# A change to a kernel

A Trainium2 kernel in raw Bass. Each change is traced through the code before it is run; then its result is given, and at the end why.

## The inputs

From the reference program:

~~~python
D_MODEL = 1024
BATCH = 1
SEQ = 256
DEPTH = 2
EPS = 1e-6
NEG_INF = -1e30
ROPE_BASE = 10000.0
MEM_LEN = 256
N_BRANCH = 3
RET_HEADS = 4
RET_QK_DIM = 128
RET_V_DIM = 128
RET_CHUNK = 128
MLA_HEADS = 8
MLA_NOPE_DIM = 64
MLA_ROPE_DIM = 32
MLA_V_DIM = 64
MLA_Q_RANK = 256
MLA_KV_RANK = 128
MLA_BLOCK = 128
SWA_HEADS = 8
SWA_KV_HEADS = 2
SWA_HEAD_DIM = 64
SWA_WINDOW = 128
REL_BUCKETS = 32
REL_MAX_DIST = 128
XA_HEADS = 4
XA_HEAD_DIM = 128
PEER_HEADS = 8
PEER_N_KEYS = 128
PEER_N_EXPERTS = PEER_N_KEYS * PEER_N_KEYS
PEER_D_KEY = 128
PEER_TOPK = 16
PEER_TOKEN_BLOCK = 128
IN_SPLITS = (
    RET_HEADS * RET_QK_DIM, RET_HEADS * RET_QK_DIM, RET_HEADS * RET_V_DIM, RET_HEADS * RET_V_DIM,
    MLA_Q_RANK, MLA_KV_RANK, MLA_ROPE_DIM,
    SWA_HEADS * SWA_HEAD_DIM, SWA_KV_HEADS * SWA_HEAD_DIM, SWA_KV_HEADS * SWA_HEAD_DIM,
    N_BRANCH * D_MODEL,
)
W_IN_COLS = sum(IN_SPLITS)
kernel_name = "hybrid_ret_mla_swa_peer_trunk"
~~~

The reference program's inputs, by name, type and shape:

~~~text
x: float32 [1, 256, 1024]
mem: float32 [1, 256, 1024]
rel_bias: float32 [32, 8]
g_mix: float32 [2, 1024]
w_in: float32 [2, 1024, 6304]
mla_q_norm: float32 [2, 256]
w_mla_qb: float32 [2, 256, 768]
mla_kv_norm: float32 [2, 128]
w_mla_kvb: float32 [2, 128, 1024]
swa_sinks: float32 [2, 8]
w_branch_ret: float32 [2, 512, 1024]
w_branch_mla: float32 [2, 512, 1024]
w_branch_swa: float32 [2, 512, 1024]
w_out: float32 [2, 1024, 1024]
g_xattn: float32 [2, 1024]
g_mem: float32 [2, 1024]
w_xq: float32 [2, 1024, 512]
w_xkv: float32 [2, 1024, 1024]
w_xo: float32 [2, 512, 1024]
g_ffn: float32 [2, 1024]
w_peer_query: float32 [2, 1024, 1024]
peer_sub_keys: float32 [2, 8, 2, 128, 64]
peer_u: float32 [2, 16384, 1024]
peer_v: float32 [2, 16384, 1024]
g_final: float32 [1024]
~~~

## The kernel

This version passes the check below. Parts that the changes do not touch are left out, as marked.

~~~python
from contextlib import ExitStack
import numpy as np
import concourse.bass as bass
from concourse import mybir
F32 = mybir.dt.float32
F32R = mybir.dt.float32r
U32 = mybir.dt.uint32
ALU = mybir.AluOpType
ACT = mybir.ActivationFunctionType
AXX = mybir.AxisListType.X
P = 128
D = 1024
DC = D // P
SEQ = 256
NT = SEQ // P
# ... lines 16 to 19 left out
MH, NOPE, ROPE, MV = 8, 64, 32, 64
# ... lines 21 to 24 left out
PH, TOPK, NK = 8, 16, 128
SLOTS = 4
# ... lines 27 to 37 left out
MIX_TILES = _tiles()
assert MIX_TILES % SLOTS == 0 and NK % SLOTS == 0
ROUNDS = (MIX_TILES + 2 * NK) // SLOTS
U_ROUND0 = MIX_TILES // SLOTS
V_ROUND0 = U_ROUND0 + NK // SLOTS
U_ROUNDS = NK // SLOTS
# ... lines 44 to 86 left out
        for half in range(2):
# ... lines 88 to 111 left out
    for step in mix_steps():
# ... lines 113 to 117 left out
def _xa_jobs():
# ... lines 119 to 121 left out
    for step in xa_steps():
# ... lines 123 to 127 left out
    for t in range(NT):
        for half in range(2):
            job("x2", t, half)
    for i in range(8):
        job("pq", i)
    for t in range(NT):
        for pair in range(PH // 2):
            for half in range(2):
                job("ps", t, pair, half)
# ... lines 137 to 143 left out
             ("rq", "rk", "rv", "sv", "qa", "kva", "kr", "sq", "sk", "rg", "gate", "xk", "xv", "xq", "pq")}
TILE_ENDS |= {("qb", 3): TILES["qb", 0], ("qb", 7): TILES["qb", 1], ("mv", 1): TILES["kvb", 0],
              ("wo", 3): TILES["wo", 7], ("xo", 3): TILES["xo", 3], ("ps", NT - 1, PH // 2 - 1, 1): TILES["keys", 0]}
# ... lines 147 to 153 stand in the diff
BANK_JOBS = [len(range(b, NJOBS, JOB_BANKS)) for b in range(JOB_BANKS)]
G_MIX, G_XA, G_MEM, G_FFN, G_Q, G_KV, SINKS = 0, 8, 16, 24, 32, 34, 35
NVEC = 43
# ... lines 157 to 160 left out
class Signal:
    def __init__(self, sem, per_layer, by=1, base=0):
        self.sem, self.per_layer, self.by, self.base = sem, per_layer, by, base
    def after(self, layer, events):
        return self.sem, (layer * self.per_layer + events) * self.by + self.base
def trunk(nc, mix_w, u_t, v_t, vecs, consts, tables, g_final, x_in, mem_in, out):
    ctx = ExitStack()
    with ctx:
        def sb(name, shape, dt=F32):
            return ctx.enter_context(nc.sbuf_tensor(name, shape, dt))
        def sig(name, per_layer=1, by=1, base=0):
            return Signal(ctx.enter_context(nc.semaphore(name)), per_layer, by, base)
        arena = sb("arena", [P, NK * SEQ])
        ring = sb("ring", [P, SLOTS, D])
        hi = sb("table_hi", [P, 2, D], F32R)
        lo = sb("table_lo", [P, 2, D], F32R)
        h_hi = sb("h_hi", [P, DC, SEQ], F32R)
        h_lo = sb("h_lo", [P, DC, SEQ], F32R)
        w_hi = sb("w_hi", [P, 2, SEQ], F32R)
        w_lo = sb("w_lo", [P, 2, SEQ], F32R)
        x = sb("x", [P, NT, D])
        hT = sb("hT", [P, DC, SEQ])
        chosen = sb("chosen", [P, 3, NT, P])
        cst = sb("cst", [P, NCONST])
        vec = sb("vec", [P, NVEC])
        stat = sb("stat", [P, 64])
        negmax = sb("negmax", [P, len(UNITS)])
        sums = sb("sums", [P, len(UNITS)])
        sinkexp = sb("sinkexp", [P, 2, 8])
        rden = sb("rden", [P, 2, 8])
# ... lines 191 to 197 stand in the diff
            a = flat[:, where[0]:where[0] + n]
            where[0] += n
            if len(dims) == 2:
# ... lines 201 to 204 left out
        gates = part(3 * DC * SEQ, 3 * DC, SEQ)
        xn = flat[:, 0:2 * D].rearrange("p (t d) -> p t d", t=NT)
        junk = flat[:, 2 * D:3 * D].rearrange("p (t d) -> p t d", t=NT)
        rsq = flat[:, 0:D].rearrange("p (t d) -> p t d", t=NT)
        gfin = flat[:, 3 * D:4 * D]
        mem = part(2 * D, NT, D)
        merged = mem.rearrange("p t d -> p (t d)").rearrange("p (c s) -> p c s", c=DC)
        memT = part(2 * D, DC, SEQ)
# ... lines 213 to 215 left out
        at_q = where[0]
# ... lines 217 to 219 left out
        at_v = where[0]
# ... lines 221 to 229 left out
        at_sw = where[0]
# ... lines 231 to 239 left out
        probT = part(2 * SEQ, 2, SEQ)
        retT = part(2 * 384, 2, 384)
        assert where[0] <= NK * SEQ, where[0]
# ... lines 243 to 250 stand in the diff
        onehot = part(PH * 256, PH * TOPK, TOPK)
        top = part(NT * PH * 2 * TOPK, NT * PH * 2, TOPK)
        topf = part(NT * PH * 2 * TOPK, NT * PH * 2, TOPK)
# ... lines 254 to 257 left out
        posf = part(2 * NT * PH * TOPK, 2 * NT, PH * TOPK)
        bestmax = part(NT * PH).unsqueeze(2)
        bestsum = part(NT * PH)
# ... lines 261 to 268 stand in the diff
        perm96 = cst[0:MQK, C_PERM96:C_PERM96 + MQK]
        iota = cst[:, C_IOTA:C_IOTA + P]
        cos, sin = tab[:, T_COS:T_COS + SEQ], tab[:, T_SIN:T_SIN + SEQ]
# ... lines 272 to 275 left out
        bank = [ctx.enter_context(nc.psum_tensor(f"bank{b}", [P, 512], F32))[:, :] for b in range(8)]
        slot_full = [sig(f"slot_full{s}", ROUNDS, 16) for s in range(SLOTS)]
        slot_done = [sig(f"slot_done{s}", ROUNDS, base=1) for s in range(SLOTS)]
        job_full = sig("job_full", len(PLAIN_JOBS))
        job_stored = [sig(f"job_stored{b}", BANK_JOBS[b], base=1) for b in range(JOB_BANKS)]
# ... lines 281 to 323 left out
        peer_added = sig("peer_added", 4, base=1)
# ... lines 325 to 332 left out
        pos_split, pos_float = sig("pos_split"), sig("pos_float")
        onehot_ready, picked, index_ready = (sig(n, 2 * NT) for n in ("onehot_ready", "picked", "index_ready"))
        best_shift, best_exp, best_sum, best_rsum, choice_made = (
# ... lines 336 to 349 stand in the diff
            sig(n) for n in ("f_sq", "f_ms", "f_root", "f_rstd", "f_scaled", "f_ready", "gf_loaded", "stored"))
        def settle(eng):
            eng.sem_inc(settled.sem, 1)
        def start(eng, *signals):
            for signal in signals:
                eng.sem_inc(signal.sem, 1)
        def tile(name, i=0):
            return ring[:, TILES[name, i] % SLOTS, :]
        def loaded(layer, name, i=0):
            n = TILES[name, i]
            return slot_full[n % SLOTS].after(layer, n // SLOTS + 1)
        def bank_of(*name):
            return bank[JOBS[name] % JOB_BANKS]
        def bank_free(layer, *name):
            k = JOBS[name]
            return job_stored[k % JOB_BANKS].after(layer, k // JOB_BANKS)
        def ends(*name):
            if name in TILE_ENDS:
                return slot_done[TILE_ENDS[name] % SLOTS].sem, 1
            return job_full.sem, 1
        def full(layer, *name):
            if name in TILE_ENDS:
                n = TILE_ENDS[name]
                return slot_done[n % SLOTS].after(layer, n // SLOTS + 1)
            return job_full.after(layer, PLAIN_JOBS[name] + 1)
        def stores(*name):
            return job_stored[JOBS[name] % JOB_BANKS].sem, 1
        def in_sbuf(layer, *name):
            k = JOBS[name]
            return job_stored[k % JOB_BANKS].after(layer, k // JOB_BANKS + 1)
# ... lines 380 to 388 stand in the diff
                with sp.Fori(0, U_ROUND0) as r:
                    for s in range(SLOTS):
                        sp.wait_ge(*slot_done[s].after(layer, r))
                        sp.dma_start(ring[:, s, :], mix_w[layer, r * SLOTS + s]).then_inc(slot_full[s].sem, 16)
                for table, first in ((u_t, U_ROUND0), (v_t, V_ROUND0)):
                    with sp.Fori(0, U_ROUNDS) as r:
                        for s in range(SLOTS):
                            sp.wait_ge(*slot_done[s].after(layer, r + first))
                            sp.dma_start(ring[:, s, :], table[layer, r * SLOTS + s]).then_inc(slot_full[s].sem, 16)
            sp.wait_ge(f_ready.sem, 1)
            sp.dma_start(out, xn).then_inc(stored.sem, 16)
            sp.wait_ge(stored.sem, 16)
        @block.gpsimd
        def _(pool):
            pool.wait_ge(cst_loaded.sem, 16)
            with pool.Fori(0, DEPTH) as layer:
                pool.wait_ge(*peer_added.after(layer, 0))
# ... lines 406 to 408 left out
                for i in range(2):
                    pool.wait_ge(*loaded(layer, "bias", i))
                    w = tile("bias", i)
                    settle(pool)
                    pool.tensor_copy(bias[:, 4 * i:4 * i + 4, :], w.rearrange("p (h s) -> p h s", h=4)) \
                        .then_inc(slot_done[TILES["bias", i] % SLOTS].sem, 1)
                for i in range(2):
                    pool.wait_ge(*slot_done[TILES["bias", i] % SLOTS].after(layer, TILES["bias", i] // SLOTS + 1))
                pool.wait_ge(*tab_loaded.after(layer, 1))
                pool.tensor_tensor(bias, bias, window.unsqueeze(1).broadcast_to([P, 8, SEQ]), ALU.add) \
# ... lines 419 to 421 left out
                settle(pool)
                pool.tensor_copy(mk[NOPE:MQK, :, :], krr[NOPE:MQK, :].unsqueeze(1).broadcast_to([ROPE, MH, SEQ])) \
                    .then_inc(kr_spread.sem, 1)
                pool.wait_ge(*kr_spread.after(layer, 1))
# ... lines 426 to 453 stand in the diff
                                           ALU.subtract).then_inc(w_low[b].sem, 1)
            pool.wait_ge(*peer_added.after(DEPTH, 0))
            pool.dma_start(gfin, g_final).then_inc(gf_loaded.sem, 16)
        @block.tensor
        def _(pe):
            def project(layer, name, i, src, cols=P):
# ... lines 460 to 463 left out
                for c in range(DC):
                    last = pe.matmul(ps[0:cols, 0:SEQ], w[:, c * P:c * P + cols], src[:, c, :],
                                     start=(c == 0), stop=(c == DC - 1))
                last.then_inc(*ends(name, i))
            def project_tok(layer, name, i, src):
# ... lines 469 to 472 left out
                for t in range(NT):
                    for c in range(DC):
                        last = pe.matmul(ps[:, t * P:t * P + P], src[:, c, t * P:t * P + P], w[:, c * P:c * P + P],
                                         start=(c == 0), stop=(c == DC - 1))
                last.then_inc(*ends(name, i))
            def turn(layer, src, *name):
                pe.wait_ge(*bank_free(layer, *name))
                ps = bank_of(*name)
                for k, s in enumerate(src):
                    last = pe.transpose(ps[:, k * P:k * P + P], s, ident)
                last.then_inc(*ends(*name))
            def turn_norm(layer, name, order):
                src = mem if name == "mem" else xn
                for t in range(NT):
                    pe.wait_ge(*normed.after(layer, 2 * order + t + 1))
                    for half in range(2):
                        turn(layer, [src[:, t, c * P:c * P + P] for c in range(4 * half, 4 * half + 4)], name, t, half)
# ... lines 490 to 499 left out
            def open_scores(layer, u):
                if u < 2:
                    pe.wait_ge(*peer_added.after(layer, 0))
# ... lines 503 to 583 left out
            def product4(layer, name, tiles, src):
                for i in range(4):
                    pe.wait_ge(*bank_free(layer, name, i))
                for n in range(tiles):
                    pe.wait_ge(*loaded(layer, name, n))
                    w = tile(name, n)
                    for i in range(4):
                        t, half = i // 2, i % 2
# ... lines 592 to 595 left out
                    if n < tiles - 1:
                        last.then_inc(slot_done[TILES[name, n] % SLOTS].sem, 1)
            pe.wait_ge(cst_loaded.sem, 16)
            with pe.Fori(0, DEPTH) as layer:
# ... lines 600 to 707 left out
                for t in range(NT):
                    for pair in range(PH // 2):
                        for p in range(2):
                            pe.wait_ge(*bank_free(layer, "ps", t, pair, p))
                            ps = bank_of("ps", t, pair, p)
                            for k in range(2):
                                h = 2 * pair + k
                                last = pe.matmul(ps[:, k * NK:k * NK + NK], pq[64 * p:64 * p + 64, h, t * P:t * P + P],
                                                 w[64 * p:64 * p + 64, h * NK:h * NK + NK], start=True, stop=True)
# ... lines 717 to 733 stand in the diff
                pe.wait_ge(*in_sbuf(layer, "ps", NT - 1, PH // 2 - 1, 1))
                for a in range(3):
# ... lines 736 to 772 stand in the diff
                act.wait_ge(*full(layer, *name))
                act.activation(dst, src, func).then_inc(*stores(*name))
            def square_sums(layer, src, junk, order, col):
# ... lines 776 to 780 left out
            def both(name, i, cols=P):
# ... lines 782 to 789 left out
            def ret_store(layer, h):
                act.wait_ge(*ret_full.after(layer, h + 1))
                act.activation(ytok[:, :, h * P:h * P + P], bank[6 + h % 2][:, 0:2 * P].rearrange("p (t e) -> p t e", t=NT),
                               ACT.Copy).then_inc(ret_stored.sem, 1)
# ... lines 794 to 796 left out
            def soft(layer, step, units):
                if step in units:
# ... lines 799 to 803 left out
                    src = bank[4 + (RH + step) % 2][:, 0:keys] if kind == "xa" else sm[:, step % 2, 0:keys]
# ... lines 805 to 807 left out
                if step - 1 in units:
# ... lines 809 to 814 left out
                    act.activation(probT[:, v % 2, 0:keys], bank[6][:, 0:keys], ACT.Copy).then_inc(probT_ready.sem, 1)
# ... lines 816 to 819 left out
            with act.Fori(0, DEPTH) as layer:
                act.wait_ge(x_loaded.sem, 16)
                act.wait_ge(*peer_added.after(layer, 0))
# ... lines 823 to 886 left out
                act.activation(h_hi[:, :, :], hT[:, :, :], ACT.Copy).then_inc(h_split.sem, 1)
                for i in range(8):
                    copy_job(layer, pq[:, i, :], bank_of("pq", i)[:, 0:SEQ], "pq", i)
                for t in range(NT):
                    for pair in range(PH // 2):
                        for p in range(2):
# ... lines 893 to 923 stand in the diff
            last.then_inc(f_sq.sem, 1)
            act.wait_ge(f_ms.sem, 1)
            act.activation(stat[:, 4:6], stat[:, 2:4], ACT.Sqrt).then_inc(f_root.sem, 1)
        @block.vector
        def _(dve):
            def norm_rows(layer, src, dst, order, col):
                dve.wait_ge(*squares.after(layer, 2 * order + 2))
                dve.tensor_scalar(stat[:, col + 2:col + 4], stat[:, col:col + 2], 1.0 / D, EPS, ALU.mult, ALU.add) \
# ... lines 932 to 935 left out
                for t in range(NT):
                    dve.tensor_scalar(dst[:, t, :], src[:, t, :], stat[:, col + 6 + t:col + 7 + t], None, ALU.mult) \
                        .then_inc(normed.sem, 1)
            def gain_store(layer, name, dst, g):
                for t in range(NT):
                    for half in range(2):
                        dve.wait_ge(*full(layer, name, t, half))
                        ps = bank_of(name, t, half)
                        dve.tensor_tensor(dst[:, 4 * half:4 * half + 4, t * P:t * P + P],
                                                ps.rearrange("p (c s) -> p c s", c=4),
                                                vec[:, g + 4 * half:g + 4 * half + 4].unsqueeze(2).broadcast_to([P, 4, P]),
                                                ALU.mult).then_inc(*stores(name, t, half))
            def rope(layer, k):
# ... lines 949 to 955 left out
                dve.tensor_tensor(cosx[0:rows, b, :], raw[0:rows, b, :], c, ALU.mult).then_inc(raw_cos.sem, 1)
                dve.wait_ge(*full(layer, "rot", *name))
                ps = bank_of("rot", *name)
                dve.tensor_tensor(sinx[0:rows, b, :], ps[0:rows, 0:SEQ], s, ALU.mult).then_inc(*stores("rot", *name))
# ... lines 960 to 970 left out
            def soft(layer, step, units):
                if step in units:
# ... lines 973 to 986 left out
                    dve.scalar_tensor_tensor(out=sm[:, step % 2, 0:keys], in0=ps[:, 0:keys],
                                             scalar=(SD if kind == "swa" else MQK) ** -0.5, in1=add,
                                             op0=ALU.mult, op1=ALU.add).then_inc(masked.sem, 1)
# ... lines 990 to 1029 left out
            with dve.Fori(0, DEPTH) as layer:
                norm_rows(layer, x, xn, 0, 0)
                dve.wait_ge(*vec_loaded.after(layer, 1))
                dve.tensor_scalar(negsink, vec[:, SINKS:SINKS + 8], -1.0, None, ALU.mult).then_inc(sink_negated.sem, 1)
# ... lines 1034 to 1043 left out
                dve.tensor_scalar(stat[:, 36:38], stat[:, 32:34], 1.0 / QR, EPS, ALU.mult, ALU.add).then_inc(qk_ms.sem, 1)
                dve.tensor_scalar(stat[:, 38:40], stat[:, 34:36], 1.0 / KVR, EPS, ALU.mult, ALU.add).then_inc(qk_ms.sem, 1)
# ... lines 1046 to 1048 left out
                for t in range(NT):
                    for k, cols in enumerate((slice(0, QR), slice(QR, QR + KVR))):
                        dve.tensor_scalar(qk[:, t, cols], qk[:, t, cols], stat[:, 44 + 2 * k + t:45 + 2 * k + t], None,
                                          ALU.mult).then_inc(qk_normed.sem, 1)
                dve.wait_ge(*ret_stored.after(layer, RH))
                ys = ytok.rearrange("p t (h e) -> p t h e", h=RH)
                for t in range(NT):
                    dve.tensor_tensor(rsq[:, t, :], ytok[:, t, :], ytok[:, t, :], ALU.mult).then_inc(ret_sq.sem, 1)
# ... lines 1057 to 1061 left out
                dve.tensor_scalar(stat[:, 48:56], rsum, 1.0 / P, EPS, ALU.mult, ALU.add).then_inc(ret_ms.sem, 1)
# ... lines 1063 to 1065 left out
                for t in range(NT):
                    dve.tensor_tensor(ys[:, t], ys[:, t], rsum[:, 4 * t:4 * t + 4].unsqueeze(2).broadcast_to([P, RH, P]),
                                      ALU.mult).then_inc(ret_scaled.sem, 1)
                dve.wait_ge(*full(layer, "tqa", 0))
                ps = bank_of("tqa", 0)
                dve.tensor_tensor(qanT, ps.rearrange("p (c s) -> p c s", c=2),
                                        vec[:, G_Q:G_Q + 2].unsqueeze(2).broadcast_to([P, 2, SEQ]), ALU.mult).then_inc(*stores("tqa", 0))
                dve.wait_ge(*full(layer, "tkv", 0))
                ps = bank_of("tkv", 0)
                dve.tensor_scalar(kvanT, ps[:, 0:SEQ], vec[:, G_KV:G_KV + 1], None, ALU.mult).then_inc(*stores("tkv", 0))
# ... lines 1076 to 1081 left out
                for i in range(4):
                    dve.wait_ge(*gate_sig.after(layer, i + 1))
                    ps = bank_of("rg", i)[:, 0:NT * P].rearrange("p (t c) -> p t c", t=NT)
                    dve.tensor_tensor(rgs[:, :, i * P:i * P + P], ps, sgm, ALU.mult).then_inc(*stores("rg", i))
                dve.wait_ge(*in_sbuf(layer, "rg", 3))
                dve.wait_ge(*ret_scaled.after(layer, 2))
                for t in range(NT):
                    dve.tensor_tensor(ytok[:, t, :], ytok[:, t, :], rgs[:, t, :], ALU.mult).then_inc(ytok_ready.sem, 1)
# ... lines 1090 to 1096 left out
                for cg in range(4):
                    for br in range(3):
                        for m in range(2):
# ... lines 1100 to 1103 left out
                            if br == 0:
                                dve.tensor_tensor(merged[:, d, :], ps[:, 0:SEQ], gate, ALU.mult).then_inc(*stores("branch", cg, br, m))
                                continue
                            dve.tensor_tensor(gate, ps[:, 0:SEQ], gate, ALU.mult).then_inc(*stores("branch", cg, br, m))
# ... lines 1108 to 1122 left out
                dve.tensor_tensor(h_lo[:, :, :], hT[:, :, :], h_hi[:, :, :].bitcast(F32), ALU.subtract).then_inc(h_split.sem, 1)
# ... lines 1124 to 1185 left out
                chosen_v = chosen[:, :, :, :].rearrange("p a t (h k) -> p a t h k", h=PH)
# ... lines 1187 to 1192 left out
                dve.tensor_tensor(best, best, bestmax.broadcast_to([P, NT * PH, TOPK]), ALU.subtract) \
# ... lines 1194 to 1201 left out
                for a in range(2):
                    for t in range(NT):
                        if n:
                            dve.wait_ge(*index_ready.after(layer, n))
                        dve.tensor_tensor(onehot, posf[:, a * NT + t, :].unsqueeze(2).broadcast_to([P, PH * TOPK, TOPK]),
                                          iota[:, 0:TOPK].unsqueeze(1).broadcast_to([P, PH * TOPK, TOPK]), ALU.is_equal) \
                            .then_inc(onehot_ready.sem, 1)
                        dve.wait_ge(*onehot_ready.after(layer, n + 1))
                        dve.tensor_tensor(oh4, oh4, topf_v[:, t, :, a, :].unsqueeze(2).broadcast_to([P, PH, TOPK, TOPK]),
                                          ALU.mult).then_inc(picked.sem, 1)
                        dve.wait_ge(*picked.after(layer, n + 1))
                        dve.tensor_reduce(chosen[:, a, t, :], onehot, AXX, ALU.add).then_inc(index_ready.sem, 1)
# ... lines 1214 to 1220 left out
                dve.tensor_tensor(chosen[:, 2, :, :].rearrange("p t (h k) -> p (t h) k", h=PH), best,
                                  bestsum.unsqueeze(2).broadcast_to([P, NT * PH, TOPK]), ALU.mult).then_inc(choice_made.sem, 1)
                for a in range(3):
# ... lines 1224 to 1249 stand in the diff
            dve.wait_ge(f_sq.sem, 1)
            dve.tensor_scalar(stat[:, 2:4], stat[:, 0:2], 1.0 / D, EPS, ALU.mult, ALU.add).then_inc(f_ms.sem, 1)
            dve.wait_ge(f_root.sem, 1)
            dve.reciprocal(stat[:, 6:8], stat[:, 4:6]).then_inc(f_rstd.sem, 1)
            dve.wait_ge(f_rstd.sem, 1)
            for t in range(NT):
                last = dve.tensor_scalar(xn[:, t, :], x[:, t, :], stat[:, 6 + t:7 + t], None, ALU.mult)
# ... lines 1257 to 1259 left out
            dve.tensor_tensor(xn, xn, gfin.unsqueeze(1).broadcast_to([P, NT, D]), ALU.mult).then_inc(f_ready.sem, 1)
def constants():
# ... lines 1262 to 1264 left out
    half = ROPE // 2
    swap = np.arange(MQK)
    swap[NOPE:] = NOPE + (np.arange(ROPE) + half) % ROPE
# ... lines 1268 to 1277 left out
    c, s = angles(half)
# ... lines 1279 to 1282 left out
    for h in range(RH):
        log_gamma = np.log(1.0 - 2.0 ** (-5.0 - h))
        tab[:, T_DECAY + h * SEQ:T_DECAY + (h + 1) * SEQ] = \
            np.where(i >= j, np.exp(log_gamma * np.maximum(i - j, 0)) * P ** -0.5, 0)
    q, k = np.arange(P)[:, None], np.arange(SEQ)[None, :]
    tab[:, T_CAUSAL:T_CAUSAL + SEQ] = np.where(k <= q + P, 0, NEG)
# ... lines 1289 to 1300 left out
    def by_columns(w, name, cols=P):
# ... lines 1302 to 1357 left out
~~~

## The check

Each version is built for the chip and then run in the instruction-level simulator with its race detector on. The run must end, and the outputs must be finite and agree with the reference within bounds. A version can fail by a data race, a semaphore race, a deadlock, NaN or inf, wrong values, a read of memory that it has not written, or a refusal by the build. The simulator fills memory that was never written with NaN and refuses most reads of bytes that still belong to an earlier tile.

## Change 1, to the kernel above

~~~diff
--- before.py
+++ after.py
@@ -147,7 +147,15 @@
 TILE_ENDS |= {("branch", cg, br, 1): TILES["branch", cg * 3 + br] for cg in range(4) for br in range(3)}
 PLAIN_JOBS = {n: k for k, n in enumerate(n for n in JOB_ORDER if n not in TILE_ENDS)}
 GATE_OF = (0, 2, 1)
-TURN_ROUND = 24
+HALF = D // 2
+CHUNK = NK // 2
+CHUNK_ROUNDS = CHUNK // SLOTS
+BATCH = 512 // CHUNK
+TURN_ROUND = CHUNK_ROUNDS - 1
+EXP_ROUND = 12
+ROUNDS_BELOW = 18
+assert EXP_ROUND < TURN_ROUND <= ROUNDS_BELOW
+assert CHUNK_ROUNDS * 2 * BATCH == SEQ
 LEAST = -3.0e38
 NJOBS = len(JOB_ORDER)
 JOB_BANKS = 4
@@ -191,7 +199,8 @@
         negsink = sb("negsink", [P, 8])[:, :]
         rowm = sb("rowm", [P, 2])
         rsum = sb("rsum", [P, 8])[:, :]
-        i1col = sb("i1col", [P, 8])
+        hot1_second = sb("hot1_second", [P, BATCH, P])
+        hot2_second = sb("hot2_second", [P, BATCH, CHUNK])
         flat = arena[:, :]
         where = [0]
         def part(n, *dims):
@@ -243,8 +252,7 @@
         xk = flat[:, at_q:at_q + 4 * SEQ].rearrange("p (h s) -> p h s", h=4)
         xq = flat[:, at_q + 4 * SEQ:at_q + 8 * SEQ].rearrange("p (h s) -> p h s", h=4)
         xv = flat[:, at_v:at_v + NT * 512].rearrange("p (t s) -> p t s", t=NT)
-        FREE_ROUNDS = 18
-        where[0] = FREE_ROUNDS * SLOTS * SEQ
+        where[0] = ROUNDS_BELOW * SLOTS * SEQ
         pq = part(8 * SEQ, 8, SEQ)
         sc = part(NT * PH * 2 * NK, NT * PH * 2, NK)
         cand = part(PH * 256, PH, 256)
@@ -261,8 +269,9 @@
         assert where[0] <= NK * SEQ, where[0]
         hflat = hT[:, :, :].rearrange("p c s -> p (c s)")
         chosenT = hflat[:, 0:3 * SEQ].rearrange("p (a s) -> p a s", a=3)
-        oh1 = hflat[:, 768:768 + 512].rearrange("p (a b) -> p a b", a=4)
-        oh2 = hflat[:, 1280:1280 + 512].rearrange("p (a b) -> p a b", a=4)
+        hot1 = [hflat[:, 768:768 + BATCH * P].rearrange("p (a b) -> p a b", a=BATCH), hot1_second[:, :, :]]
+        hot2 = [chosen[:, :, :, :].rearrange("p a t n -> p (a t n)")[:, 0:BATCH * CHUNK].rearrange("p (a b) -> p a b", a=BATCH),
+                hot2_second[:, :, :]]
         pre = arena[:, :].rearrange("p (g s) -> p g s", g=NK)
         ident = cst[:, C_ID:C_ID + P]
         perm = cst[:, C_PERM:C_PERM + P]
@@ -336,14 +345,14 @@
             sig(n) for n in ("best_shift", "best_exp", "best_sum", "best_rsum", "choice_made"))
         choice_turned = sig("choice_turned", 3)
         choiceT_ready = sig("choiceT_ready", 3)
-        high_ready = [sig(f"high_ready{b}", NK) for b in range(2)]
-        pair_used = [sig(f"pair_used{b}", NK, base=1) for b in range(2)]
-        pre_stored = [sig(f"pre_stored{b}", NK // 4, base=1) for b in range(4)]
-        i1_copied = sig("i1_copied", SEQ // 8)
-        oh1_ready = [sig(f"oh1_ready{s}", SEQ // 4, base=1) for s in range(4)]
-        oh2_ready = [sig(f"oh2_ready{s}", SEQ // 4) for s in range(4)]
-        oh_used = [sig(f"oh_used{s}", SEQ // 4, base=1) for s in range(4)]
-        spread_used = [sig(f"spread_used{b}", SEQ // 8, base=1) for b in range(2)]
+        high_ready = [sig(f"high_ready{h}", NK) for h in range(4)]
+        part_used = [sig(f"part_used{h}", NK, base=1) for h in range(4)]
+        low_first = [sig(f"low_first{b}", NK) for b in range(2)]
+        pre_stored = [sig(f"pre_stored{b}", U_ROUNDS, base=1) for b in range(SLOTS)]
+        hot2_open = [sig(f"hot2_open{b}", U_ROUNDS) for b in range(2)]
+        hot_ready = [sig(f"hot_ready{b}", U_ROUNDS) for b in range(2)]
+        spread = [sig(f"spread{b}", U_ROUNDS, base=1) for b in range(2)]
+        cells_gated = [sig(f"cells_gated{b}", U_ROUNDS, base=1) for b in range(2)]
         w_high = [sig(f"w_high{b}", NK // 2) for b in range(2)]
         w_low = [sig(f"w_low{b}", NK // 2) for b in range(2)]
         f_sq, f_ms, f_root, f_rstd, f_scaled, f_ready, gf_loaded, stored = (
@@ -380,9 +389,7 @@
         block = ctx.enter_context(nc.Block())
         @block.sync
         def _(sp):
-            start(sp, *slot_done, *job_stored, peer_added, *pair_used, *pre_stored, oh1_ready[3], *oh_used, *spread_used)
-            for s in range(3):
-                start(sp, oh1_ready[s])
+            start(sp, *slot_done, *job_stored, peer_added, *part_used, *pre_stored, *spread, *cells_gated)
             sp.dma_start(cst[:, :], consts).then_inc(cst_loaded.sem, 16)
             sp.dma_start(x[:, :, :], x_in).then_inc(x_loaded.sem, 16)
             with sp.Fori(0, DEPTH) as layer:
@@ -426,28 +433,15 @@
                 settle(pool)
                 with pool.Fori(0, U_ROUNDS) as r:
                     for s in range(SLOTS):
-                        pool.wait_ge(*high_ready[s % 2].after(layer, r * 2 + s // 2 + 1))
-                        pool.tensor_tensor(lo[:, s % 2, :], ring[:, s, :], hi[:, s % 2, :].bitcast(F32),
+                        b = s % 2
+                        pool.wait_ge(*high_ready[2 * b].after(layer, r * 2 + s // 2 + 1))
+                        pool.tensor_tensor(lo[:, b, 0:HALF], ring[:, s, 0:HALF], hi[:, b, 0:HALF].bitcast(F32),
+                                           ALU.subtract).then_inc(low_first[b].sem, 1)
+                        pool.wait_ge(*high_ready[2 * b + 1].after(layer, r * 2 + s // 2 + 1))
+                        pool.tensor_tensor(lo[:, b, HALF:D], ring[:, s, HALF:D], hi[:, b, HALF:D].bitcast(F32),
                                            ALU.subtract).then_inc(slot_done[s].sem, 1)
-                pool.wait_ge(*choiceT_ready.after(layer, 3))
-                settle(pool)
-                with pool.Fori(0, SEQ // 8) as q:
-                    pool.wait_ge(*oh1_ready[3].after(layer, q * 2))
-                    settle(pool)
-                    pool.tensor_copy(i1col[:, :], chosenT[:, 0, bass.ds(q * 8, 8)]).then_inc(i1_copied.sem, 1)
-                    pool.wait_ge(*i1_copied.after(layer, q + 1))
-                    for j in range(8):
-                        pool.wait_ge(*oh_used[j % 4].after(layer, q * 2 + j // 4))
-                        settle(pool)
-                        pool.tensor_scalar(oh1[:, j % 4, :], iota, i1col[:, j:j + 1], None, ALU.is_equal) \
-                            .then_inc(oh1_ready[j % 4].sem, 1)
-                pool.wait_ge(*spread_used[1].after(layer, SEQ // 8))
-                settle(pool)
                 with pool.Fori(0, NK // 2) as r:
                     for b in range(2):
-                        pool.wait_ge(*pair_used[b].after(layer, NK // 2 + r))
-                        settle(pool)
-                        pool.tensor_copy(w_hi[:, b, :], pre[:, bass.ds(r * 2 + b, 1), :].squeeze(1)).then_inc(w_high[b].sem, 1)
                         pool.wait_ge(*w_high[b].after(layer, r + 1))
                         settle(pool)
                         pool.tensor_tensor(w_lo[:, b, :], pre[:, bass.ds(r * 2 + b, 1), :].squeeze(1), w_hi[:, b, :].bitcast(F32),
@@ -717,17 +711,31 @@
                             last.then_inc(*ends("ps", t, pair, p))
                 pe.wait_ge(*h_split.after(layer, 2))
                 settle(pe)
-                def pre_activations(r):
+                def spread_gates(chunk, q, b):
+                    step = q + chunk * CHUNK_ROUNDS
+                    pe.wait_ge(*cells_gated[b].after(layer, step))
+                    pe.wait_ge(*hot_ready[b].after(layer, step + 1))
+                    for k in range(BATCH):
+                        last = pe.matmul(bank[b][:, k * CHUNK:k * CHUNK + CHUNK], hot1[b][:, k, :], hot2[b][:, k, :],
+                                         start=True, stop=True)
+                    last.then_inc(spread[b].sem, 1)
+                def pre_activations(r, q=None):
                     for s in range(SLOTS):
                         b = s % 2
-                        pe.wait_ge(*slot_done[s].after(layer, U_ROUND0 + r + 1))
+                        if q is not None and b == 0:
+                            spread_gates(0, q, s // 2)
                         pe.wait_ge(*pre_stored[s].after(layer, r))
-                        for c in range(DC):
-                            cols = slice(c * P, c * P + P)
-                            for k, (a, h) in enumerate(((hi, h_hi), (hi, h_lo), (lo, h_hi))):
-                                last = pe.matmul(bank[4 + s][:, 0:SEQ], a[:, b, cols], h[:, c, :],
-                                                 start=(c == 0 and k == 0), stop=(c == DC - 1 and k == 2))
-                        last.then_inc(pair_used[b].sem, 1)
+                        for half in range(2):
+                            if half == 0:
+                                pe.wait_ge(*low_first[b].after(layer, r * 2 + s // 2 + 1))
+                            else:
+                                pe.wait_ge(*slot_done[s].after(layer, U_ROUND0 + r + 1))
+                            for c in range(4 * half, 4 * half + 4):
+                                cols = slice(c * P, c * P + P)
+                                for k, (a, h) in enumerate(((hi, h_hi), (hi, h_lo), (lo, h_hi))):
+                                    last = pe.matmul(bank[4 + s][:, 0:SEQ], a[:, b, cols], h[:, c, :],
+                                                     start=(c == 0 and k == 0), stop=(c == DC - 1 and k == 2))
+                            last.then_inc(part_used[2 * b + half].sem, 1)
                 with pe.Fori(0, TURN_ROUND) as r:
                     pre_activations(r)
                 pe.wait_ge(*choice_made.after(layer, 1))
@@ -736,37 +744,35 @@
                     for t in range(NT):
                         last = pe.transpose(bank[a][:, t * P:t * P + P], chosen[:, a, t, :], ident)
                     last.then_inc(choice_turned.sem, 1)
-                with pe.Fori(TURN_ROUND, U_ROUNDS) as r:
-                    pre_activations(r)
-                pe.wait_ge(*choiceT_ready.after(layer, 3))
-                settle(pe)
-                with pe.Fori(0, SEQ // 8) as q:
-                    for b in range(2):
-                        pe.wait_ge(*spread_used[b].after(layer, q))
-                        for s in range(4):
-                            pe.wait_ge(*oh1_ready[s].after(layer, q * 2 + b + 1))
-                            pe.wait_ge(*oh2_ready[s].after(layer, q * 2 + b + 1))
-                            pe.matmul(bank[b][:, s * NK:s * NK + NK], oh1[:, s, :], oh2[:, s, :], start=True, stop=True) \
-                                .then_inc(oh_used[s].sem, 1)
+                pre_activations(TURN_ROUND)
+                with pe.Fori(0, CHUNK_ROUNDS) as q:
+                    pre_activations(q + CHUNK_ROUNDS, q)
                 for s in range(4):
                     pe.wait_ge(*pre_stored[s].after(layer, U_ROUNDS))
-                def down(r, first, final):
+                def down(r, q=None, first=False, final=False):
                     for s in range(SLOTS):
                         b = s % 2
-                        pe.wait_ge(*slot_done[s].after(layer, V_ROUND0 + r + 1))
+                        if q is not None and b == 0:
+                            spread_gates(1, q, s // 2)
                         pe.wait_ge(*w_low[b].after(layer, r * 2 + s // 2 + 1))
-                        for i in range(4):
-                            t, half = i // 2, i % 2
-                            tok, cols = slice(t * P, t * P + P), slice(half * 512, half * 512 + 512)
-                            for k, (a, v) in enumerate(((w_hi, hi), (w_hi, lo), (w_lo, hi))):
-                                last = pe.matmul(bank[4 + i][:, :], a[:, b, tok], v[:, b, cols],
-                                                 start=(first and s == 0 and k == 0),
-                                                 stop=(final and s == SLOTS - 1 and k == 2))
-                        last.then_inc(pair_used[b].sem, 1)
-                down(0, True, False)
-                with pe.Fori(1, U_ROUNDS - 1) as r:
-                    down(r, False, False)
-                down(U_ROUNDS - 1, False, True)
+                        for half in range(2):
+                            if half == 0:
+                                pe.wait_ge(*low_first[b].after(layer, NK // 2 + r * 2 + s // 2 + 1))
+                            else:
+                                pe.wait_ge(*slot_done[s].after(layer, V_ROUND0 + r + 1))
+                            for t in range(NT):
+                                tok, cols = slice(t * P, t * P + P), slice(half * HALF, half * HALF + HALF)
+                                for k, (a, v) in enumerate(((w_hi, hi), (w_hi, lo), (w_lo, hi))):
+                                    last = pe.matmul(bank[4 + 2 * t + half][:, :], a[:, b, tok], v[:, b, cols],
+                                                     start=(first and s == 0 and k == 0),
+                                                     stop=(final and s == SLOTS - 1 and k == 2))
+                            last.then_inc(part_used[2 * b + half].sem, 1)
+                down(0, 0, first=True)
+                with pe.Fori(1, CHUNK_ROUNDS) as r:
+                    down(r, r)
+                with pe.Fori(CHUNK_ROUNDS, U_ROUNDS - 1) as r:
+                    down(r)
+                down(U_ROUNDS - 1, final=True)
         @block.scalar
         def _(act):
             def copy_job(layer, dst, src, *name, func=ACT.Copy):
@@ -893,31 +899,57 @@
                             j = (t * PH + 2 * pair) * 2 + p
                             copy_job(layer, sc[:, j:j + 3:2, :],
                                      bank_of("ps", t, pair, p)[:, 0:2 * NK].rearrange("p (a n) -> p a n", a=2), "ps", t, pair, p)
-                def high(first, r, s):
-                    b = s % 2
-                    act.wait_ge(*slot_full[s].after(layer, first + r + 1))
-                    act.wait_ge(*pair_used[b].after(layer, (first - U_ROUND0) * 2 + r * 2 + s // 2))
-                    act.activation(hi[:, b, :], ring[:, s, :], ACT.Copy).then_inc(high_ready[b].sem, 1)
-                def gelu(r, s):
-                    act.wait_ge(*pair_used[s % 2].after(layer, r * 2 + s // 2 + 1))
-                    act.activation(pre[:, bass.ds(r * SLOTS + s, 1), :].squeeze(1), bank[4 + s][:, 0:SEQ], ACT.Gelu) \
-                        .then_inc(pre_stored[s].sem, 1)
+                def high(r, s):
+                    for half in range(2):
+                        part, cols = 2 * (s % 2) + half, slice(half * HALF, half * HALF + HALF)
+                        if half == 0:
+                            act.wait_ge(*slot_full[s].after(layer, U_ROUND0 + r + 1))
+                        act.wait_ge(*part_used[part].after(layer, r * 2 + s // 2))
+                        act.activation(hi[:, s % 2, cols], ring[:, s, cols], ACT.Copy).then_inc(high_ready[part].sem, 1)
+                def high_ahead(r, s):
+                    high(r + (s + 2) // SLOTS, (s + 2) % SLOTS)
                 def u_round(r):
                     for s in range(SLOTS):
-                        high(U_ROUND0, r, s)
-                        if s:
-                            gelu(r, s - 1)
-                    gelu(r, SLOTS - 1)
-                with act.Fori(0, FREE_ROUNDS) as r:
+                        high_ahead(r, s)
+                        act.wait_ge(*part_used[2 * (s % 2) + 1].after(layer, r * 2 + s // 2 + 1))
+                        act.activation(pre[:, bass.ds(r * SLOTS + s, 1), :].squeeze(1), bank[4 + s][:, 0:SEQ], ACT.Gelu) \
+                            .then_inc(pre_stored[s].sem, 1)
+                def w_part(r, s):
+                    b = s % 2
+                    act.wait_ge(*part_used[2 * b + 1].after(layer, NK // 2 + r * 2 + s // 2))
+                    act.activation(w_hi[:, b, :], pre[:, bass.ds(r * SLOTS + s, 1), :].squeeze(1), ACT.Copy).then_inc(w_high[b].sem, 1)
+                def v_round(r, opens_chunk=False, final=False):
+                    for s in range(SLOTS):
+                        if final and s >= 2:
+                            break
+                        high_ahead(r + U_ROUNDS, s)
+                        if opens_chunk and s == 2:
+                            for b in range(2):
+                                act.wait_ge(*cells_gated[b].after(layer, 2 * CHUNK_ROUNDS))
+                        w_part(r + (s + 2) // SLOTS, (s + 2) % SLOTS)
+                high(0, 0)
+                high(0, 1)
+                act.preload_act_table(ACT.Gelu)
+                with act.Fori(0, EXP_ROUND) as r:
                     u_round(r)
                 act.wait_ge(*best_shift.after(layer, 1))
                 act.activation(best, best, ACT.Exp).then_inc(best_exp.sem, 1)
+                act.preload_act_table(ACT.Gelu)
+                with act.Fori(EXP_ROUND, TURN_ROUND) as r:
+                    u_round(r)
                 act.wait_ge(*choice_made.after(layer, 1))
-                with act.Fori(FREE_ROUNDS, U_ROUNDS) as r:
+                with act.Fori(TURN_ROUND, U_ROUNDS) as r:
                     u_round(r)
-                with act.Fori(0, U_ROUNDS) as r:
-                    for s in range(SLOTS):
-                        high(V_ROUND0, r, s)
+                for b in range(2):
+                    act.wait_ge(*cells_gated[b].after(layer, CHUNK_ROUNDS))
+                w_part(0, 0)
+                w_part(0, 1)
+                with act.Fori(0, CHUNK_ROUNDS - 1) as r:
+                    v_round(r)
+                v_round(CHUNK_ROUNDS - 1, opens_chunk=True)
+                with act.Fori(CHUNK_ROUNDS, U_ROUNDS - 1) as r:
+                    v_round(r)
+                v_round(U_ROUNDS - 1, final=True)
             act.wait_ge(*peer_added.after(DEPTH, 0))
             for t in range(NT):
                 last = act.activation(xn[:, t, :], x[:, t, :], ACT.Square, accum_out=stat[:, t:t + 1])
@@ -1224,26 +1256,65 @@
                     dve.wait_ge(*choice_turned.after(layer, a + 1))
                     dve.tensor_copy(chosenT[:, a, :], bank[a][:, 0:SEQ]).then_inc(choiceT_ready.sem, 1)
                 dve.wait_ge(*choiceT_ready.after(layer, 3))
-                for b in range(4):
+                def hots(chunk, q, b):
+                    step = q + chunk * CHUNK_ROUNDS
+                    toks = bass.ds(q * (2 * BATCH) + b * BATCH, BATCH)
+                    def over(a, n):
+                        return chosenT[:, a, toks].unsqueeze(2).broadcast_to([P, BATCH, n])
+                    dve.wait_ge(*spread[b].after(layer, step))
+                    dve.tensor_tensor(hot2[b], iota[:, chunk * CHUNK:chunk * CHUNK + CHUNK].unsqueeze(1)
+                                      .broadcast_to([P, BATCH, CHUNK]), over(1, CHUNK), ALU.is_equal).then_inc(hot2_open[b].sem, 1)
+                    dve.tensor_tensor(hot1[b], iota.unsqueeze(1).broadcast_to([P, BATCH, P]), over(0, P), ALU.is_equal)
+                    dve.wait_ge(*hot2_open[b].after(layer, step + 1))
+                    dve.tensor_tensor(hot2[b], hot2[b], over(2, CHUNK), ALU.mult).then_inc(hot_ready[b].sem, 1)
+                def gate_cells(chunk, q, b):
+                    dve.wait_ge(*spread[b].after(layer, q + chunk * CHUNK_ROUNDS + 1))
+                    cell = pre[:, chunk * CHUNK:chunk * CHUNK + CHUNK, bass.ds(q * (2 * BATCH) + b * BATCH, BATCH)]
+                    dve.tensor_tensor(cell, bank[b][:, :].rearrange("p (k n) -> p n k", k=BATCH), cell, ALU.mult) \
+                        .then_inc(cells_gated[b].sem, 1)
+                def v_low(r, s):
+                    b = s % 2
+                    for half in range(2):
+                        cols = slice(half * HALF, half * HALF + HALF)
+                        dve.wait_ge(*high_ready[2 * b + half].after(layer, NK // 2 + r * 2 + s // 2 + 1))
+                        last = dve.tensor_tensor(lo[:, b, cols], ring[:, s, cols], hi[:, b, cols].bitcast(F32), ALU.subtract)
+                        if half == 0:
+                            last.then_inc(low_first[b].sem, 1)
+                        else:
+                            last.then_inc(slot_done[s].sem, 1)
+                def v_lows_ahead(r, b):
+                    for s in (2 * b, 2 * b + 1):
+                        v_low(r + (s + 2) // SLOTS, (s + 2) % SLOTS)
+                hots(0, 0, 0)
+                hots(0, 0, 1)
+                for b in range(SLOTS):
+                    dve.wait_ge(*pre_stored[b].after(layer, CHUNK_ROUNDS))
+                settle(dve)
+                with dve.Fori(0, CHUNK_ROUNDS - 1) as q:
+                    for b in range(2):
+                        gate_cells(0, q, b)
+                        hots(0, q + 1, b)
+                for b in range(2):
+                    gate_cells(0, CHUNK_ROUNDS - 1, b)
+                    hots(1, 0, b)
+                for b in range(SLOTS):
                     dve.wait_ge(*pre_stored[b].after(layer, U_ROUNDS))
-                settle(dve)
-                with dve.Fori(0, SEQ // 8) as q:
+                v_low(0, 0)
+                v_low(0, 1)
+                with dve.Fori(0, CHUNK_ROUNDS - 1) as q:
                     for b in range(2):
-                        for s in range(4):
-                            dve.wait_ge(*oh_used[s].after(layer, q * 2 + b))
-                            tok = q * 8 + b * 4 + s
-                            dve.tensor_scalar(oh2[:, s, :], iota, chosenT[:, 1, bass.ds(tok, 1)], chosenT[:, 2, bass.ds(tok, 1)],
-                                              ALU.is_equal, ALU.mult).then_inc(oh2_ready[s].sem, 1)
-                        dve.wait_ge(*oh_used[3].after(layer, q * 2 + b + 1))
-                        cell = pre[:, :, bass.ds(q * 8 + b * 4, 4)]
-                        dve.tensor_tensor(cell, bank[b][:, :].rearrange("p (s n) -> p n s", s=4), cell, ALU.mult) \
-                            .then_inc(spread_used[b].sem, 1)
-                with dve.Fori(0, U_ROUNDS) as r:
-                    for s in range(SLOTS):
-                        dve.wait_ge(*high_ready[s % 2].after(layer, NK // 2 + r * 2 + s // 2 + 1))
-                        dve.tensor_tensor(lo[:, s % 2, :], ring[:, s, :], hi[:, s % 2, :].bitcast(F32), ALU.subtract) \
-                            .then_inc(slot_done[s].sem, 1)
-                dve.wait_ge(*pair_used[1].after(layer, NK))
+                        gate_cells(1, q, b)
+                        hots(1, q + 1, b)
+                        v_lows_ahead(q, b)
+                for b in range(2):
+                    gate_cells(1, CHUNK_ROUNDS - 1, b)
+                    v_lows_ahead(CHUNK_ROUNDS - 1, b)
+                with dve.Fori(CHUNK_ROUNDS, U_ROUNDS - 1) as r:
+                    for b in range(2):
+                        v_lows_ahead(r, b)
+                v_lows_ahead(U_ROUNDS - 1, 0)
+                for b in range(2):
+                    dve.wait_ge(*part_used[2 * b + 1].after(layer, NK))
                 for i in range(4):
                     xs = x[:, i // 2, (i % 2) * 512:(i % 2) * 512 + 512]
                     dve.tensor_tensor(xs, xs, bank[4 + i][:, :], ALU.add).then_inc(peer_added.sem, 1)
~~~

### Trace

**Step 1. Hunks in order.**
- Constants: HALF=512, CHUNK=64, CHUNK_ROUNDS=16, BATCH=8, TURN_ROUND 24→15, EXP_ROUND=12, ROUNDS_BELOW=18.
- SBUF: `i1col` is dropped; `hot1_second` [P,8,128] and `hot2_second` [P,8,64] are added.
- Views: `hot1[0]` on hT columns 768..1791, `hot2[0]` on the first 512 columns of `chosen`.
- Semaphores: `high_ready` and `part_used` per (buffer, half), `low_first`, `hot2_open`, `hot_ready`, `spread`, `cells_gated`; the `start` list follows.
- Pool: U low parts in halves; the one-hot loop and the `w_hi` copy go.
- PE: `spread_gates` in banks 0/1, woven into U rounds 16..31 and V rounds 0..15; `down` by halves.
- Act: `high` by halves and two slots ahead; `w_part` takes over `w_hi`; Gelu table preloads.
- DVE: `hots`, `gate_cells`, `v_low`, and new last waits.

**Step 2. Does SBUF still hold it?** Bytes per partition: arena 131072; ring 16384 (147456); hi and lo 16384 (163840); h_hi and h_lo 16384 (180224); w_hi and w_lo 4096 (184320); x 8192 (192512); hT 8192 (200704); chosen 3072 (203776). The cst views named total 128+128+96+128=480 columns, 1920 (205696). vec 172, stat 256 (206124). sinkexp and rden 128, negsink 32, rowm 8, rsum 32 (206324). The new tensors add 4096+2048, giving 212468. negmax and sums depend on `UNITS`, which is left out; 40 units would add 320, giving 212788. The Trainium skill's SBUF page gives 224−16, about 208 KiB. Next to nothing remains. `NCONST`, `UNITS` and the allocator's rounding are unseen, so a refusal remains possible but is not shown.

**Step 3. Do the semaphore totals per layer match?** `high_ready[part]`: rounds 0..63, two slots per buffer, 128=NK. Act calls `high(0,0)`, `high(0,1)`, then `u_round` 0..31 reaches (32,1), and `v_round` reaches (63,3), with `final` stopping after s=1. `part_used`: 64 in U and 64 in V. `low_first`: 64 from Pool, 64 from DVE. `hots` per b: 16 for chunk 0 (q=0 outside, 1..15 in the loop) and 16 for chunk 1, so 32=U_ROUNDS. `spread` and `cells_gated`: 16+16. Every `base=1` signal is in `start(sp, ...)`; `low_first`, `hot2_open` and `hot_ready` have base 0 and are not there. The counts agree.

**Step 4. Can two incrementers of one semaphore be confused?** `low_first[b]` and `slot_done[s]` pass from Pool to DVE. DVE's first V increment waits `high_ready` at 65, which Act issues after `part_used` shows 64 uses, which PE reaches only after `low_first` 64 and the U `slot_done`. The order is fixed.

**Step 5. hi/lo reuse by halves.** Act writes `hi[:, b, cols]` after `part_used[part].after(layer, r*2+s//2)`. PE's half 0 reads c=0..3, columns 0..511, and half 1 the rest, each with its own increment. Pool's write of lo follows `high_ready` of that half, so PE's earlier read is over. For half 0 PE waits only `low_first`, yet hi is also complete because the subtract read it after `high_ready`. SP's refill follows `slot_done` on the second subtract; is the first subtract's ring read over? On DVE the queue is strict FIFO, and each Q7 core takes its own partitions in order. No core reads another core's output here.

**Step 6. U schedule.** u_round(0), s=0: `high(0,2)` waits for use (0,0), which needs only `high(0,0)`, issued earlier. Then Gelu of slot 0. At s=2: `high(1,0)` waits for use (0,2), whose high is already out. Middle, r=15: the write to pre is below ROUNDS_BELOW and follows `choice_made`. Last, r=31: s=2 takes `high(32,0)`, with slot_full at U_ROUND0+33=V_ROUND0+1. Rounds 18 and up, which overlay the selection scratch, come after `choice_made`. The exponent at round 12 waits on `best_shift`, which the printed DVE lines do not tie to later U rounds.

**Step 7. Overlays.** `hot2[0]` writes into `chosen` while PE might still transpose it? DVE has waited `choiceT_ready` 3, hence `choice_turned` 3. hot1[0] ends at 1792, under 2048, and starts after chosenT's 768. Its bytes were already one-hot scratch. `spread_gates` overwrites banks 0/1 after `hot_ready`, hence after DVE copied those banks to chosenT.

**Step 8. One-hot values and the product.** `hot2` is equality, then `hot2_open` is waited before the in-place multiply, so DVE's same-engine read-after-write is covered. `hot1` has no increment, but `hot_ready` comes on a later DVE instruction. Product: [128 i1] × [64 i2], eight tokens in 512 columns, one full bank. Each is `start=True, stop=True`; clearing bits of neighbouring columns harms nothing since none accumulates. `gate_cells` views bank as [P,64,8], matching cell `pre[:, 64, 8]`, with one PSUM input. Tokens q·16+b·8 cover 0..255 at q=15, b=1.

**Step 9. Are gates applied between the Gelu and w?** Chunk 0 waits `pre_stored` 16 on all four slots: groups 0..63. Act then writes groups 64 up, disjoint. Chunk 1 waits `pre_stored` 32. `w_part(0,0)` waits `cells_gated` 16 for both b. Groups 64 up start with w_part(16,0), in v_round(15) at s=2, after `cells_gated` 32. Pool reads pre after `w_high`, so it inherits this.

**Step 10. Deadlock in V?** Round 0: PE `spread_gates(1,0,0)` has hots(1,0,0). Slots 0,1 have `v_low(0,0)`, `v_low(0,1)` and w_part ahead. DVE: gate b=0, hots(1,1,0), v_low(0,2) and (0,3), which need uses (0,0) and (0,1); both proceed. PE at s=2 spreads b=1, then uses (0,2); DVE gates b=1 and goes on to v_low(1,0). Round 15: Act `high(16,0)` needs use (15,2), which needs spread(1,15,1); its hots came in trip 14. Act then waits for both gates; DVE does gate(1,15,1) before v_low(16,0). No cycle. The last call, after the loop, ends with v_low(31,3).

**Step 11. w and the output banks.** `w_part` waits `part_used[2b+1]` at 64+n, and both halves of `down` read w_hi before that increment. Pool's removed waits are inherited through `w_high`. Bank 4+2t+half matches DVE's `bank[4 + i]`. `start` falls on s=0, k=0 for each bank; all Gelu reads are over by `pre_stored` 32. The final DVE waits cover both buffers, and TensorE matmuls complete in program order.

**Step 12. Build items.** `bass.ds` now also gets plain integers (w_part(0,0), gate_cells(0,15,b)); `preload_act_table` is a new builder call whose definition is not shown. Operands otherwise respect engines: Pool touches SBUF only.

**Step 13. Weighing.** No ordering fault or wrong index was found. The riskiest new access is chunk 1's gating of pre while Act reads pre for w, closed by `cells_gated[b].after(layer, 2 * CHUNK_ROUNDS)`. The residual risk is the space margin, next to nothing, a refusal if anything. The forecast is a pass.

Verdict before the run: it passes the check (chance of passing: 80 in 100).

### Result

The version passed the check.

## Why change 1 passed

A near version deadlocked:

~~~text
DeadlockException: Deadlock detected!
simulate(): machine quiescent with 13 timeline(s) still parked — deadlock:
  Core 0: ACT waits for PE, PE waits for DVE, DVE waits for ACT.
  The program has branches, so an instruction said to be still to come may never run.
  Core 0: ACT is stuck at I-4347 (Activation, kernel.py:906): part_used0 (Sem190) is 31 and must be >= 32. PE I-2686 (Matmult, kernel.py:734) adds 1 on each pass of its loop, and PE is stuck in that loop at I-2795; 13 more instructions would add to it.
  Core 0: PE is stuck at I-2795 (RegisterAlu, just before kernel.py:743): choice_made (Sem183) is 0 and must be >= 1. DVE I-6312 (Ten
~~~

From that version to this one:

~~~diff
--- before.py
+++ after.py
@@ -153,4 +153,7 @@
 BATCH = 512 // CHUNK
 TURN_ROUND = CHUNK_ROUNDS - 1
+EXP_ROUND = 12
+ROUNDS_BELOW = 18
+assert EXP_ROUND < TURN_ROUND <= ROUNDS_BELOW
 assert CHUNK_ROUNDS * 2 * BATCH == SEQ
 LEAST = -3.0e38
@@ -250,6 +253,5 @@
         xq = flat[:, at_q + 4 * SEQ:at_q + 8 * SEQ].rearrange("p (h s) -> p h s", h=4)
         xv = flat[:, at_v:at_v + NT * 512].rearrange("p (t s) -> p t s", t=NT)
-        FREE_ROUNDS = 18
-        where[0] = FREE_ROUNDS * SLOTS * SEQ
+        where[0] = ROUNDS_BELOW * SLOTS * SEQ
         pq = part(8 * SEQ, 8, SEQ)
         sc = part(NT * PH * 2 * NK, NT * PH * 2, NK)
@@ -928,10 +930,14 @@
                 high(0, 0)
                 high(0, 1)
-                with act.Fori(0, FREE_ROUNDS) as r:
+                act.preload_act_table(ACT.Gelu)
+                with act.Fori(0, EXP_ROUND) as r:
                     u_round(r)
                 act.wait_ge(*best_shift.after(layer, 1))
                 act.activation(best, best, ACT.Exp).then_inc(best_exp.sem, 1)
+                act.preload_act_table(ACT.Gelu)
+                with act.Fori(EXP_ROUND, TURN_ROUND) as r:
+                    u_round(r)
                 act.wait_ge(*choice_made.after(layer, 1))
-                with act.Fori(FREE_ROUNDS, U_ROUNDS) as r:
+                with act.Fori(TURN_ROUND, U_ROUNDS) as r:
                     u_round(r)
                 for b in range(2):
~~~

The place most easily broken is the cycle ACT, PE, DVE around the top-k choice. PE leaves its plain U loop after `TURN_ROUND` = 15 rounds and waits on `choice_made`. DVE makes that only after Act's `Exp` on `best`, given as `best_exp`. Act must therefore issue the `Exp` without needing a use that PE makes only in round 15 or later.

Here it does. `with act.Fori(0, EXP_ROUND) as r:` ends with `u_round(11)`, whose furthest demands are rounds 11 and 12: its last `high_ahead` is `high(12, 1)`, waiting for use (11,3). PE supplies all of that. `assert EXP_ROUND < TURN_ROUND <= ROUNDS_BELOW` fixes the order. Rounds 12 to 14 run after the `Exp` and need nothing beyond PE's round 14.

In the near version Act ran `act.Fori(0, FREE_ROUNDS)`, 18 rounds, before the `Exp`. PE's 15 rounds raise `part_used0` by 30, and `base=1` makes 31. Act's `u_round(15)` at s=0 calls `high(15, 2)`, which waits for use (15,0): 31 uses and the base, so 32. That is the message: `part_used0` 31, PE stuck with `choice_made` 0. The message also says that DVE waits for ACT. The semaphore of that wait is cut off and DVE's wait line is left out of the print; `best_exp` is the likely one, since the product that signals `choice_made` reads `best`.

On a chip. No chip run of this version is shown, and a pass in the simulator leaves that open.

The trace in hindsight. The forecast was right. Step 6 decided it, but thinly: it tied rounds 18 and up to `choice_made` and said the exponent "waits on `best_shift`", without counting PE's 15 rounds against Act's 12 before the `Exp`, the very margin that the near version lacked. Its remark on `best_shift` covered only the printed DVE lines and left the left-out ones open.

Step 10 counts rounds from the start of V: its `high(16,0)` is the call `high(48,0)` that v_round(15) makes at s=2. That call does need use (15,2), and hots(1,15,1) does come in trip q=14, so the step stands.

The result settles the space doubt of step 2 and the builder calls doubted in step 12.

To carry over. When one engine's round loop stops to wait for a choice that another engine helps to make, count the last round whose uses the helper needs before its own contribution, look-ahead included, and compare it with the round where the first engine stops.
